# A change to a kernel

A Trainium2 kernel in raw Bass. Each change is traced through the code before it is run; then its result is given, and at the end why.

## The inputs

From the reference program:

~~~python
D_MODEL = 1024
BATCH = 1
SEQ = 128
DEPTH = 2
DEC_BATCH = 1
DEC_SEQ = 512
PAST_LEN = 128
GRID_W = 64
ROPE_BASE = 10000.0
EPS = 1e-6
Q_BLOCK = 128
DA_HEADS = 4
DA_DH = 64
DA_OUT = DA_HEADS * 2 * DA_DH
MLA_HEADS = 8
MLA_Q_RANK = 256
MLA_KV_RANK = 128
MLA_NOPE = 64
MLA_ROPE = 32
MLA_V = 64
MLA_OUT = MLA_HEADS * MLA_V
SWA_HEADS = 8
SWA_KV_HEADS = 2
SWA_DH = 64
WINDOW = 128
W_BLOCK = 128
SWA_OUT = SWA_HEADS * SWA_DH
IN_SIZES = (DA_OUT, DA_OUT, DA_OUT, MLA_Q_RANK, MLA_KV_RANK, MLA_ROPE,
            SWA_HEADS * SWA_DH, SWA_KV_HEADS * SWA_DH, SWA_KV_HEADS * SWA_DH)
IN_COLS = 3 * DA_OUT + MLA_Q_RANK + MLA_KV_RANK + MLA_ROPE + SWA_HEADS * SWA_DH + 2 * SWA_KV_HEADS * SWA_DH
N_EXPERTS = 16
EXPERT_FF = 1024
CAPACITY_FACTOR = 2
kernel_name = 'hybrid_flow_prefix_diffmla_swa_ec'
~~~

The reference program's inputs, by name, type and shape:

~~~text
x_prompt: float32 [1, 128, 1024]
x_sample: float32 [1, 512, 1024]
cache_da_k: float32 [1, 2, 128, 4, 128]
cache_da_v: float32 [1, 2, 128, 4, 128]
cache_mla_ckv: float32 [1, 2, 128, 128]
cache_mla_krope: float32 [1, 2, 128, 32]
cache_swa_k: float32 [1, 2, 128, 2, 64]
cache_swa_v: float32 [1, 2, 128, 2, 64]
c: float32 [1, 1024]
c_ctx: float32 [1024]
w_ada: float32 [2, 1024, 6144]
b_ada: float32 [2, 6144]
norm1: float32 [2, 1024]
norm2: float32 [2, 1024]
w_in: float32 [2, 1024, 2720]
da_lq1: float32 [2, 64]
da_lk1: float32 [2, 64]
da_lq2: float32 [2, 64]
da_lk2: float32 [2, 64]
da_subln: float32 [2, 128]
mla_q_norm: float32 [2, 256]
mla_w_qb: float32 [2, 256, 768]
mla_kv_norm: float32 [2, 128]
mla_w_kvb: float32 [2, 128, 1024]
swa_sink: float32 [2, 8]
w_gate: float32 [2, 1024, 3072]
w_br_da: float32 [2, 512, 1024]
w_br_mla: float32 [2, 512, 1024]
w_br_swa: float32 [2, 512, 1024]
w_o: float32 [2, 1024, 1024]
w_router: float32 [2, 1024, 16]
w_ff1: float32 [2, 16, 1024, 1024]
w_ff3: float32 [2, 16, 1024, 1024]
w_ff2: float32 [2, 16, 1024, 1024]
final_norm: float32 [1024]
~~~

## The kernel

This version passes the check below. Parts that the changes do not touch are left out, as marked.

~~~python
import math
from contextlib import ExitStack
import numpy as np
import concourse.bass as bass
from concourse import mybir
FP32 = mybir.dt.float32
FP32R = mybir.dt.float32r
ALU = mybir.AluOpType
ACT = mybir.ActivationFunctionType
AX = mybir.AxisListType
P = 128
D = 1024
KT = D // P
DEPTH = 2
NLAT, NPR, NCTX = 512, 128, 128
T = NLAT + NPR
TT = T // P
PRT = TT - 1
LT = NLAT // P
KEYS = NLAT + NCTX + NPR
KEY_TILES = KEYS // P
GRID_W = 64
ROPE_BASE = 10000.0
EPS = 1e-6
DA_H, DH = 4, 64
QR, KVR, MROPE, MNOPE, MV, MH = 256, 128, 32, 64, 64, 8
MQ = MNOPE + MROPE
SW_H, SW_KV = 8, 2
# ... lines 29 to 34 left out
NE, FF = 16, 1024
CAP_L, CAP_P = 2 * NLAT // NE, 2 * NPR // NE
CAP = CAP_L + CAP_P
PAIRS = NE // 2
SLOTS_P = NE * CAP_P
NEG = -1.0e30
# ... lines 41 to 46 left out
    at, out = 0, {}
    for name, width in parts:
# ... lines 49 to 51 left out
CONST, CONST_COLS = _layout([
    ("ident", P), ("ones", P), ("mask", 4 * P),
    ("iota", CAP_L), ("parts", 2), ("tok_id", LT), ("cos64", NLAT), ("sin64", NLAT), ("cos32", NLAT), ("sin32", NLAT)])
ROWS, NROWS = _layout([
    ("b_ada", 48), ("norm1", KT), ("norm2", KT), ("q_norm", 2), ("kv_norm", 1), ("subln", 1),
    ("final", KT), ("c", KT), ("c_ctx", KT), ("b_next", 16)])
def shape_constants():
# ... lines 59 to 66 left out
    before = np.where(p[None, :] >= p[:, None], 0.0, NEG)
    after = np.where(p[None, :] <= p[:, None], 0.0, NEG)
# ... lines 69 to 73 left out
    row, col = (tok // GRID_W).astype(np.float32), (tok % GRID_W).astype(np.float32)
# ... lines 75 to 91 left out
ADA_FIRST = 4
ADA = [(0, b) for b in range(12)] + [(1, b) for b in range(ADA_FIRST)] + [(1, b) for b in range(ADA_FIRST, 12)]
def chunk_plan():
    loads, frees, at = [], [], {}
    blocks = iter(range(len(ADA)))
    def block(l, kind, c0, width=512):
# ... lines 98 to 100 left out
    def dense(l, name, kind, c0, width=512):
        at[l, name] = len(loads)
# ... lines 103 to 124 left out
        for kind, width in (("qb", MH * MQ), ("kvb", MH * (MNOPE + MV))):
# ... lines 126 to 148 left out
def late_blocks(l):
    return range(10, 12 + ADA_FIRST) if l == 0 else range(22, 24)
# ... lines 151 to 154 left out
    at, out = 0, {}
# ... lines 156 to 159 left out
DA_N, SW_N, MLA_N = TT * DA_H, TT * SW_H, TT * MH
MLA_GROUPS = 3 * MH
SW_P = SW_H // 2
SW_PAIRS = TT * SW_P
PAIR_MM, PAIR_T, PAIR_O = 6, 6, 8
MM, _mm_dense = _turns([
# ... lines 166 to 172 stand in the diff
assert MM_LAYER % 2 == 0
# ... lines 174 to 180 stand in the diff
TR["combine_p"] = TR["cols_next"] + 1
T_LAYER = TR["combine_p"] + 1
OO, _o_dense = _turns([("da", DA_N), ("mla", MLA_GROUPS), ("sw", SW_PAIRS), ("pairs", 0)])
O_LAYER = _o_dense + PAIRS * PAIR_O
# ... lines 185 to 198 left out
    for t_, c_, (c0, width) in zip(turns, chunks, cols):
# ... lines 200 to 214 left out
    turn, place, c0, width = H_TILES[q]
# ... lines 216 to 238 left out
    p, o, at = {}, {}, 0
# ... lines 240 to 249 left out
            at += 1
    return p, o
# ... lines 252 to 260 stand in the diff
    ctx = ExitStack()
    with ctx:
# ... lines 263 to 274 left out
        ctx.enter_context(nc.sbuf_tensor("arena", [P, ARENA], FP32))
        place["end"] = 0
        def sem(name):
            return ctx.enter_context(nc.semaphore(name))
# ... lines 279 to 291 left out
        tmp = [sb(f"tmp{i}", [P, T]) for i in range(3)]
        rstd = tmp_r = sb("rstd", [P, T])
        dw_tmp = [rounded(f"dw_tmp{i}", "tmp2", i * HALF * P, [P, HALF, P]) for i in range(2)]
        const = sb("const", [P, CONST_COLS])
        rows = sb("rows", [NROWS, P])
        cols = sb("cols", [P, NROWS])
        mod = sb("mod", [P, 48, 2])
        gain = sb("gain", [P, 2, KT, 2])
        c_t = sb("c_t", [P, KT, 32])
        ada_sum = sb("ada_sum", [P, 512])
        silu_t = sb("silu_t", [P, 2 * KT])
        bc = sb("bc", [P, 4 * DH + SW_H + 2])
# ... lines 304 to 306 left out
        stat = sb("stat", [P, 64])
        wr = sb("wr", [P, KT, NE])
        pos_t = sb("pos_t", [P, TT, NE])
        aff = sb("aff", [P, TT, NE])
        def c_(name, rows_=slice(0, P)):
            lo, hi = CONST[name]
            return const[rows_, lo:hi]
# ... lines 314 to 316 left out
        def view(at, *shape):
            n = int(np.prod(shape))
            assert at + n <= SCRATCH, (at, shape)
            v = scratch[:, at:at + n]
            if len(shape) == 1:
                return v
            if len(shape) == 2:
                return v.rearrange("p (a b) -> p a b", b=shape[1])
            return v.rearrange("p (a b c) -> p a b c", b=shape[1], c=shape[2])
        ident = c_("ident")
        ones = c_("ones")
# ... lines 328 to 351 left out
        xe_p = view(0, KT, SLOTS_P)
# ... lines 353 to 355 left out
        x_hi = [rounded("xa_hi", "scratch", 6144, [P, KT, CAP]), rounded("xb_hi", "scratch", 7424, [P, KT, P])]
        x_lo = [rounded("xa_lo", "scratch", 6784, [P, KT, CAP]), rounded("xb_lo", "scratch", 8448, [P, KT, P])]
# ... lines 358 to 364 left out
        slot_of = view(14080, LT, PAIRS * 3)
# ... lines 366 to 369 left out
        x_rows, tokens = flat[:, 0:D], flat[:, 2 * D:2 * D + NLAT]
        hot_p = view(15104, NE, CAP_P)
        hotw_p = view(15360, NE, CAP_P)
        hotw_pt = view(15616, 2, P)
# ... lines 374 to 379 stand in the diff
        mm = [ctx.enter_context(nc.psum_tensor(f"mm{i}", [P, 1024], FP32)) for i in range(2)]
        tp = ctx.enter_context(nc.psum_tensor("tp", [P, 1024], FP32))
# ... lines 382 to 384 left out
        mm_full = [sem(f"mm{i}_full") for i in range(2)]
        mm_empty = [sem(f"mm{i}_empty") for i in range(2)]
        t_full, t_empty = sem("t_full"), sem("t_empty")
# ... lines 388 to 390 left out
        small_in, ctx_kin, ctx_vin, sw_vin, wr_in = (sem("small_in"), sem("ctx_kin"), sem("ctx_vin"),
                                                     sem("sw_vin"), sem("wr_in"))
# ... lines 393 to 396 left out
        sq0_ready, sq0_used = sem("sq0_ready"), sem("sq0_used")
        last_sq, last_even, last_odd = sem("last_sq"), sem("last_even"), sem("last_odd")
        sq_ready, sq_used, var_ready, r0_ready = sem("sq_ready"), sem("sq_used"), sem("var_ready"), sem("r0_ready")
        scaled, h_ready = sem("scaled"), sem("h_ready")
        da_roped, da_kctx_sent, nm_ready, p_mixed = (sem("da_roped"), sem("da_ctx_done"), sem("nm_ready"),
# ... lines 402 to 410 left out
        mg_hi_ready, mg_ready = sem("mg_hi_ready"), sem("mg_ready")
# ... lines 412 to 419 stand in the diff
        dw_hi_ready, dw_ready, dw_used = sem("dw_hi_ready"), sem("dw_ready"), sem("dw_used")
# ... lines 421 to 426 stand in the diff
        pool_waited = sem("pool_waited")
# ... lines 428 to 444 left out
        def wait_mm_full(eng, l, j, e=None):
            eng.wait_ge(mm_full[j % 2], mm_count(l, j, e))
        def wait_mm_empty(eng, l, j, e=None):
            eng.wait_ge(mm_empty[j % 2], mm_count(l, j, e))
        def wait_mm_read(eng, l, j, e=None):
            eng.wait_ge(mm_empty[j % 2], mm_count(l, j, e) + 1)
        def wait_t_full(eng, l, j, e=None):
            eng.wait_ge(t_full, t_count(l, j, e))
        def wait_t_empty(eng, l, j, e=None):
            eng.wait_ge(t_empty, t_count(l, j, e))
# ... lines 455 to 473 left out
        def sw_slot(u, what, m=0, n=1):
            lo = 10 * (u % 4) + 2 * ("max", "neg", "sum", "sink", "weight").index(what) + m
            return stat[:, lo:lo + n]
# ... lines 477 to 505 left out
        def ada_plan(l, g):
            begin, copied, turned, kept = [[[] for _ in range(KT)] for _ in range(4)]
# ... lines 508 to 602 left out
        def _(pool):
# ... lines 604 to 608 left out
            for l in range(DEPTH):
# ... lines 610 to 612 left out
                def ada_consumed(blocks):
                    for n in blocks:
                        pool.wait_ge(ada_full, n + 1)
                        pool.sem_inc(chunks_free, 2)
# ... lines 617 to 652 left out
                for u in range(SW_PAIRS):
                    width = len(sw_tiles(u // SW_P)[0]) * P
                    pool.wait_ge(sw_weight, l * SW_PAIRS + u + 1)
                    for m in range(2):
                        last = pool.tensor_scalar(sw_p[u % 3][m][:, 0:width], sw_p[u % 3][m][:, 0:width],
                                                  sw_slot(u, "weight", m), 1.0, ALU.mult, ALU.mult)
                    last.then_inc(sw_scaled, 1)
                for mb in range(2):
                    ada_consumed(gate_blocks(l, 2, mb))
# ... lines 662 to 668 stand in the diff
                    pool.indirect_dma_start(x_rows, None, a["h_rows"], bass.IndirectOffsetOnAxis(slot_row, 0))\
                        .then_inc(x_rows_in, 16)
                def pair(e, last_pair=False):
                    for n in range(PAIR_CHUNKS):
                        pool.wait_ge(w_ready, pair_part(l, e, n * UNITS + UNITS - 1))
                        pool.sem_inc(chunks_free, 1)
                        if n == after(SLOTS_AT) + 1 and not last_pair:
                            fetch(e + 1)
                pool.wait_ge(rows_stored, 16 * LT * (l + 1))
                pool.dma_start(tokens, a["const"][:, CONST_COLS:]).then_inc(tokens_in, 16)
# ... lines 679 to 688 left out
        def _(pe):
# ... lines 690 to 704 left out
            def norm_of_x(l, turn, n):
                pe.wait_ge(sum_ready, n)
                wait_mm_empty(pe, l, turn)
                for lo, hi in ((0, 512), (512, T)):
                    last = pe.matmul(mm[turn % 2][:, lo:hi], ones, tmp[2][:, lo:hi], start=True, stop=True)
                last.then_inc(mm_full[turn % 2], 1)
            def norm_sum(l, turn, sq0, tiles):
                wait_mm_empty(pe, l, turn)
                for k in range(tiles):
                    pe.wait_ge(sq_ready, l * PER_LAYER["sq_ready"] + (sq0 + k + 1))
                    for lo, hi in ((0, 512), (512, T)):
                        last = pe.matmul(mm[turn % 2][:, lo:hi], ones, tmp[k % 2][:, lo:hi],
                                         start=(k == 0), stop=(k == tiles - 1))
                    last.then_inc(sq_used if k < tiles - 1 else mm_full[turn % 2], 1)
            def wait_chunks(l, i, n, e=None):
                for c in range(i, i + n):
# ... lines 721 to 728 stand in the diff
                    wait_chunk(pe, i)
                    for kk in range(HALF):
                        last = pe.matmul(oo[n % 2][32 * kk:32 * (kk + 1), 0:512], c_t[:, half * HALF + kk, :],
                                         chunk(i)[:, kk, :], start=(half == 0), stop=(half == 1),
                                         tile_position=(0, 32 * kk))
                last.then_inc(ada_full, 1)
            def ada_turn(n):
                pe.wait_ge(ada_read, n + 1)
                for m in range(4):
# ... lines 738 to 743 stand in the diff
                out = h_out(j)
# ... lines 745 to 824 left out
            for l in range(DEPTH):
# ... lines 826 to 1065 left out
                def sw_turned():
                    pe.wait_ge(o_lo_ready, l * PER_LAYER["o_lo"] + 8)
                    wait_o_read(pe, l, OO["sw"] + SW_PAIRS - 2)
                    wait_o_read(pe, l, OO["sw"] + SW_PAIRS - 1)
# ... lines 1070 to 1074 left out
                def find_slots(turn, e, of):
                    pe.wait_ge(hot_ready, l * PAIRS + of + 1)
                    wait_t_empty(pe, l, turn, e)
                    for t in range(LT):
# ... lines 1079 to 1119 stand in the diff
                    last = pe.transpose(tp[:, t * NE:(t + 1) * NE], cum_e[0:NE, t * P:(t + 1) * P], ident[0:NE, 0:NE])
                last.then_inc(t_full, 1)
                find_slots(TR["slots"], None, 0)
                pe.wait_ge(hotp_ready, l + 1)
                wait_t_read(pe, l, TR["h_tok"] + TT - 1)
                for g in range(2):
# ... lines 1126 to 1131 left out
                    last.then_inc(mm_full[j % 2], 1)
# ... lines 1133 to 1246 left out
        def _(act):
            def copy(out, in_, scale=1.0):
                return act.activation(out, in_, ACT.Copy, scale=scale)
            def squares_of_x(ready, used, used0, tile_ready):
                for k in range(KT):
                    if k >= 3:
                        act.wait_ge(used, used0 + k - 2)
                    tile_ready(k)
                    act.activation(tmp[k % 2 if k else 2][:, :], x[:, k, :], ACT.Square).then_inc(ready, 1)
            def load_log():
                act.activation(stat[0:1, 62:63], const[0:1, 0:1], ACT.Ln)
            def first_rstd(l, n):
                act.wait_ge(var_ready, l * PER_LAYER["var_ready"] + (n + 1))
# ... lines 1260 to 1271 stand in the diff
                    u = 2 * q + half
                    if q > 0:
# ... lines 1274 to 1279 left out
            def ada_copy(n):
                act.wait_ge(ada_full, n + 1)
                if n >= 1:
                    act.wait_ge(ada_turned, n)
                copy(ada_sum[:, :], oo[n % 2][:, :]).then_inc(ada_read, 1)
# ... lines 1285 to 1316 left out
            def exps(l, i, j, out, width, sum_at):
                act.wait_ge(nm_ready, l * NM_LAYER + (i + 1))
                wait_mm_full(act, l, j)
                act.activation(out, mm[j % 2][:, 0:width], ACT.Exp, bias=stat[:, sum_at:sum_at + 1],
                               accum_out=stat[:, sum_at + 16:sum_at + 17])
            for l in range(DEPTH):
                if l == 0:
                    act.wait_ge(cols_ready, 1)
                    lo, hi = ROWS["c"][0], ROWS["c_ctx"][1]
                    act.activation(silu_t[:, :], cols[:, lo:hi], ACT.Exp, scale=-1.0).then_inc(silu_e, 1)
                if l == 0:
# ... lines 1328 to 1330 left out
                    ada_copy(1)
                load_log()
                first_rstd(l, 0)
                act.wait_ge(lam_e, l + 1)
                act.activation(lam[:, 2:4], lam[:, 0:2], ACT.Exp).then_inc(lam_e_done, 1)
# ... lines 1336 to 1342 stand in the diff
                act.drain()
                act.wait_ge(x_spilled, l * 16 + 16)
                for k in range(KT):
                    copy(h_hi[:, k, :], h[:, k, :]).then_inc(h_hi_ready, 1)
                for t in range(TT):
                    j = MM["da_v"] + t
                    wait_mm_full(act, l, j)
                    copy(da_v[:, t if t < LT else PRT + 1, :], mm[j % 2][:, 0:512]).then_inc(mm_empty[j % 2], 1)
                for m in range(4):
# ... lines 1352 to 1354 left out
                    copy(da_q[:, m, :], h_out(j), DH ** -0.5).then_inc(mm_empty[j % 2], 1)
# ... lines 1356 to 1376 left out
                def da_exps(i):
                    maps, _ = da_maps(i)
                    for m in range(2):
                        wait_mm_read(act, l, MM["da_s"] + 2 * i + m)
                        act.activation(maps[m], maps[m], ACT.Exp, bias=da_slot(i, "neg", m), scale=-1.0,
                                       accum_out=da_slot(i, "sum", m))
# ... lines 1383 to 1488 left out
                copy(sw_vraw, h_out(j)).then_inc(mm_empty[j % 2], 1)
                wait_t_full(act, l, TR["sw_vt"])
                copy(sw_v[:, 0:LT, :], tp[:, 0:NLAT].rearrange("p (t c) -> p t c", c=P))
                copy(sw_v[:, PRT + 1, :], tp[:, NLAT:T]).then_inc(t_empty, 1)
                wait_t_read(act, l, TR["sw_vt"])
                act.dma_start(a["new_swa_v"][0, l].rearrange("t h d -> t (h d)"), sw_v[:, PRT + 1, :]).then_inc(v_sent, 16)
                wait_t_full(act, l, TR["sw_new"])
                act.wait_ge(new_sent, l * NEW_STORES * 16 + 48)
                copy(new_out[:, 0:P], tp[:, 0:P]).then_inc(t_empty, 1)
                wait_t_read(act, l, TR["sw_new"])
                act.dma_start(a["new_swa_k"][0, l].rearrange("t h d -> t (h d)"), new_out[:, 0:P]).then_inc(new_sent, 16)
# ... lines 1500 to 1511 stand in the diff
                def sw_turn_even(u):
                    width = len(sw_tiles(u // SW_P)[0]) * P
                    wait_t_full(act, l, TR["sw"] + u)
                    copy(pt[:, 0, 0:width], tp[:, 0:width]).then_inc(t_empty, 1)
                for s in range(SW_PAIRS + 2):
# ... lines 1517 to 1522 left out
                wait_o_full(act, l, OO["sw"] + SW_PAIRS - 1)
                hi_of_tile(l, H_AT["sw_gate"] + 1, (0,))
                wait_o_read(act, l, OO["sw"] + SW_PAIRS - 2)
                wait_o_read(act, l, OO["sw"] + SW_PAIRS - 1)
# ... lines 1527 to 1532 left out
                    wait_mm_read(act, l, MM["o"] + k)
# ... lines 1534 to 1562 stand in the diff
                        m = UNITS * n + u
# ... lines 1564 to 1606 left out
                def pair(e, before=None, last_pair=False):
                    for n in range(2, PAIR_CHUNKS if last_pair else PAIR_CHUNKS + 2):
# ... lines 1609 to 1630 left out
                        if n == 21:
# ... lines 1632 to 1637 stand in the diff
                with act.Fori(1, PAIRS - 1) as e:
                    act.activation(stat[0:1, 62:63], const[0:1, 0:1], ACT.Silu)
                    pair(e, e - 1)
                pair(PAIRS - 1, PAIRS - 2, True)
                outputs(BO, PAIRS - 1, True)
                if l + 1 < DEPTH:
                    wait_t_full(act, l, TR["cols_next"])
                    copy(cols[:, :], tp[:, 0:NROWS]).then_inc(t_empty, 1)
                    act.drain()
                    act.sem_inc(cols_ready, 1)
                for k in range(KT):
                    if k == 2:
                        act.wait_ge(ye_stored, 32 * PAIRS * l + (32 * PAIRS + 32))
# ... lines 1651 to 1664 left out
        def _(dve):
            def tt(out, in0, in1, op):
                return dve.tensor_tensor(out, in0, in1, op)
            def ts(out, in0, s1, op0, s2=None, op1=None):
                if op1 is None:
                    return dve.tensor_scalar(out, in0, s1, None, op0)
                return dve.tensor_scalar(out, in0, s1, s2, op0, op1)
            def stt(out, in0, s, in1, op0, op1):
                return dve.scalar_tensor_tensor(out=out, in0=in0, scalar=s, in1=in1, op0=op0, op1=op1)
            groups = ((0, NLAT, 0), (NLAT, T, 1))
            def refine_rstd(l, turn, n, width, meanwhile=None):
                wait_mm_full(dve, l, turn)
                ts(tmp[2][:, :], mm[turn % 2][:, 0:T], 1.0 / width, ALU.mult, EPS, ALU.add).then_inc(var_ready, 1)
                dve.drain()
                dve.sem_inc(mm_empty[turn % 2], 1)
                if meanwhile is not None:
                    meanwhile()
                dve.wait_ge(r0_ready, l * PER_LAYER["r0_ready"] + (n + 1))
                tt(tmp[2][:, :], tmp[2][:, :], rstd[:, :], ALU.mult)
                dve.drain()
                tt(tmp[2][:, :], tmp[2][:, :], rstd[:, :], ALU.mult)
                dve.drain()
                ts(tmp[2][:, :], tmp[2][:, :], -0.5, ALU.mult, 1.5, ALU.add)
# ... lines 1688 to 1698 stand in the diff
                    for lo, hi, g in groups:
                        last = stt(h[:, k, lo:hi], x[:, k, lo:hi], gain[:, n, k, g:g + 1], rstd[:, lo:hi],
                                   ALU.mult, ALU.mult)
                    last.then_inc(scaled, 1)
# ... lines 1703 to 1716 left out
            def ada_keep(n):
                b = ADA[n][1]
                row = (ROWS["b_next"] if ADA[n][0] > 0 and b < ADA_FIRST else ROWS["b_ada"])[0] + 4 * b
                dve.wait_ge(ada_turned, n + 1)
                tt(mod[:, 4 * b:4 * b + 4, :], oo[n % 2][:, 0:8].rearrange("p (m g) -> p m g", g=2),
                   cols[:, row:row + 4].unsqueeze(2).to_broadcast([P, 4, 2]), ALU.add).then_inc(ada_done, 1)
# ... lines 1723 to 1753 left out
            def merge(l, g, turn, first, q0, turned=None, beside=None, first_halves=(0, 1)):
                _, _, _, kept = ada_plan(l, g)
# ... lines 1756 to 1789 left out
            for l in range(DEPTH):
# ... lines 1791 to 1806 left out
                def lambdas():
# ... lines 1808 to 1811 left out
                    dve.tensor_reduce(lam[:, 0:2], bc[:, 0:4 * DH].rearrange("p (g d) -> p g d", g=2)[:, :, 0:DH],
                                      AX.X, ALU.add).then_inc(lam_e, 1)
                    if l > 0:
                        dve.wait_ge(cols_ready, l + 1)
# ... lines 1816 to 1822 stand in the diff
                if l == 0:
                    ada_keep(2)
                    ada_keep(3)
# ... lines 1826 to 2000 left out
                sinks = bc[:, 4 * DH:4 * DH + SW_H]
                ts(stat[:, 48:56], sinks, -1.0, ALU.mult)
                dve.drain()
                def sw_maxima(u):
                    t, p = divmod(u, SW_P)
                    tiles, at = sw_tiles(t)
                    width = len(tiles) * P
                    j = MM["sw_s"] + u
                    lo = CONST["mask"][0] + at
# ... lines 2010 to 2024 stand in the diff
                    dve.drain()
                    dve.reciprocal(sw_slot(u, "weight", 0, 2), sw_slot(u, "weight", 0, 2)).then_inc(sw_weight, 1)
                def sw_turn_odd(u):
                    width = len(sw_tiles(u // SW_P)[0]) * P
                    wait_t_full(dve, l, TR["sw"] + u)
                    dve.tensor_copy(pt[:, 1, 0:width], tp[:, 512:512 + width]).then_inc(sw_turned_odd, 1)
                def sw_keep(u):
                    t, p = divmod(u, SW_P)
                    o = OO["sw"] + u
                    wait_o_full(dve, l, o)
                    dve.tensor_copy(sw_q[:, p, t * P:(t + 1) * P], oo[o % 2][:, 0:P]).then_inc(o_empty[o % 2], 1)
# ... lines 2036 to 2045 stand in the diff
                        sw_keep(s - 3)
                dve.drain()
                dve.sem_inc(small_free, 1)
                lo_of_tile(l, H_AT["sw_gate"] + 1, (0,))
# ... lines 2050 to 2055 stand in the diff
                    j = MM["o"] + m
                    if m + 1 < KT:
                        lo_of_tile(l, H_AT["o"] + m + 1)
                    wait_mm_full(dve, l, j)
                    for lo, hi, g in groups:
                        last = stt(x[:, m, lo:hi], h_out(j)[:, lo:hi], mod[:, 16 + m, g:g + 1], x[:, m, lo:hi],
# ... lines 2062 to 2088 stand in the diff
                dve.tensor_reduce(stat[:, 0:TT], aff[:, :, :], AX.X, ALU.add)
                dve.drain()
                dve.reciprocal(stat[:, 0:TT], stat[:, 0:TT])
                dve.drain()
                tt(aff[:, :, :], aff[:, :, :], stat[:, 0:TT].unsqueeze(2).to_broadcast([P, TT, NE]), ALU.mult)\
                    .then_inc(aff_ready, 1)
                dve.drain()
# ... lines 2096 to 2117 stand in the diff
                    dve.tensor_tensor_scan(cum_e[e16, lo:hi], ones_e[e16, lo:hi], mask_e[e16, lo:hi], 0.0,
# ... lines 2119 to 2124 stand in the diff
                def f(v):
# ... lines 2126 to 2294 left out
~~~

## The check

Each version is built for the chip and then run in the instruction-level simulator with its race detector on. The run must end, and the outputs must be finite and agree with the reference within bounds. A version can fail by a data race, a semaphore race, a deadlock, NaN or inf, wrong values, a read of memory that it has not written, or a refusal by the build. The simulator fills memory that was never written with NaN and refuses most reads of bytes that still belong to an earlier tile. The race detector takes semaphore waits and drains, with what follows from them, as order. Queue order serves between TensorE's matmuls and transposes, except in the row-tile case below; on another engine it does not order a compute instruction's write after an earlier compute instruction's read, whatever the distance. It also counts as data races, when nothing orders them, two engines on one PSUM bank and 32-partition quadrant, reads included; two matmuls from different row tiles of one tiling mode into one bank and quadrant; and two Pool instructions in which different Q7 cores both read or both write the same 16 partitions, the cores being counted from each operand's start partition. A wait on an engine's compute instruction covers its earlier compute instructions. Most reads of SBUF or PSUM bytes last written under another tensor's name are refused, padding included.

## Change 1, to the kernel above

~~~diff
--- before.py
+++ after.py
@@ -166,7 +166,7 @@
     ("norm1", 1), ("da_v", TT), ("da_q", 4), ("da_k", 4), ("da_s", 2 * DA_N),
     ("da_out", 16), ("mla_in", 10), ("mla_v", KEY_TILES),
     ("mla_heads", MLA_N + 2 * MH), ("mla_out", 16), ("sw_kv", 2),
-    ("sw_s", SW_PAIRS), ("sw_out", 16), ("o", 8), ("norm2", 1), ("router", 1), ("gather_p", 2),
+    ("sw_s", SW_PAIRS), ("sw_out", 16), ("o", 8), ("norm2", 1), ("late", 1), ("gather_p", 2),
     ("pairs", 0)])
 MM_LAYER = _mm_dense + PAIRS * PAIR_MM
 MM_USES = [(MM_LAYER + 1) // 2, MM_LAYER // 2]
@@ -174,7 +174,7 @@
 T_BEFORE = TT + 1
 TR, _t_dense = _turns([
     ("da_ctx", 1), ("da_new", 1), ("da", DA_N + TT), ("mla_ctx", 1), ("mla_new", 1),
-    ("mla", MLA_N), ("sw_ctx", 1), ("sw_vt", 1), ("sw_new", 1), ("sw", SW_PAIRS), ("aff", 1), ("h_tok", TT),
+    ("mla", MLA_N), ("sw_ctx", 1), ("sw_vt", 1), ("sw_new", 1), ("sw", SW_PAIRS), ("raw", 1), ("lg_t", 1), ("aff", 1), ("h_tok", TT),
     ("pos", 1), ("slots", 1), ("hot_p", 1), ("rows", 1), ("pairs", 0)])
 T_AF0, T_AF1, T_SLOTS, T_BF0, T_BF1, T_GATHER = [TR["pairs"] + n for n in range(PAIR_T)]
 TR["cols_next"] = _t_dense + PAIRS * PAIR_T - 2
@@ -252,9 +252,9 @@
 DA_TP, DA_TO = t_order(DA_N, DA_H, False)
 NEW_STORES = 4
 SMALL_LOADS = [16, 31]
-NM_LAYER = MLA_N + SW_N
+NM_LAYER = MLA_N + SW_PAIRS
 PER_LAYER = {
-    "sq_ready": KT + 3, "sq_used": KT, "var_ready": 4, "r0_ready": 4,
+    "sq_ready": KT + 3, "sq_used": KT - 1, "var_ready": 4, "r0_ready": 4,
     "scaled": 2 * KT, "h_ready": 2 * KT, "o_hi": TT + 8, "o_lo": 8, "branch": 3 * KT,
 }
 def build(nc, a):
@@ -374,6 +374,8 @@
         ROWS_OF = (CAP, P)
         LAT_OF = (slice(0, CAP_L), slice(P - CAP_L, P))
         PR_OF = (slice(CAP_L, CAP), slice(0, CAP_P))
+        wrg = view(2560, 2, KT, NE)
+        lb_e = stat[:, 10:12]
         lgt_e, work_e, mask_e = view(9472, T), view(10112, T), view(10752, T)
         cum_e = view(11392, T)
         ones_e, top8 = view(12032, T), view(12672, 8)
@@ -412,8 +414,8 @@
         c_normed, kr_ready, mq_roped = sem("c_normed"), sem("kr_ready"), sem("mq_roped")
         ml_weight, ml_scaled = sem("ml_weight"), sem("ml_scaled")
         sw_kready, sw_roped = sem("sw_kready"), sem("sw_roped")
-        sw_sink_in, sw_summed, sw_weight, sw_scaled, sw_turned_odd = (
-            sem("sw_sink_in"), sem("sw_summed"), sem("sw_weight"), sem("sw_scaled"), sem("sw_turned_odd"))
+        sw_summed, sw_weight, sw_scaled, sw_turned_odd = (
+            sem("sw_summed"), sem("sw_weight"), sem("sw_scaled"), sem("sw_turned_odd"))
         x_ready, sum_ready = sem("x_ready"), sem("sum_ready")
         x_spilled, x_back = sem("x_spilled"), [sem(f"x_back{i}") for i in range(2)]
         h_hi_ready, h_lo_ready = sem("h_hi_ready"), sem("h_lo_ready")
@@ -421,6 +423,7 @@
         ada_full, ada_read, ada_turned, ada_done = (sem("ada_full"), sem("ada_read"), sem("ada_turned"),
                                                     sem("ada_done"))
         lg_ready, lg_e, aff_ready, pos_ready = sem("lg_ready"), sem("lg_e"), sem("aff_ready"), sem("pos_ready")
+        wrg_ready, rstd_ready, lgt_ready = sem("wrg_ready"), sem("rstd_ready"), sem("lgt_ready")
         hotp_ready, hot_ready = sem("hotp_ready"), sem("hot_ready")
         rows_stored, tokens_in, slots_ready, x_rows_in = (sem("rows_stored"), sem("tokens_in"), sem("slots_ready"),
                                                           sem("x_rows_in"))
@@ -662,7 +665,16 @@
                     consumed(branch_turn(MM["sw_out"], 4 * mb + 3), 3)
                 consumed(MM["o"] + 3, 2)
                 consumed(MM["o"] + 7, 2)
-                ada_consumed(late_blocks(l))
+                late = list(late_blocks(l))
+                ada_consumed(late[:1])
+                pool.wait_ge(rstd_ready, l + 1)
+                for k in range(KT):
+                    pool.tensor_tensor(h[:, k, :], x[:, k, :], rstd[:, :], ALU.mult).then_inc(scaled, 1)
+                    if k == 1:
+                        ada_consumed(late[1:2])
+                    if k == 4:
+                        ada_consumed(late[2:3])
+                ada_consumed(late[3:])
                 def fetch(of):
                     pool.wait_ge(slots_ready, l * PAIRS + of + 1)
                     pool.sem_inc(pool_waited, 1)
@@ -721,8 +733,10 @@
                     wait_chunk(pe, c, e)
             def weight(i, k, c0, c1):
                 return chunk(i + k // HALF)[:, k % HALF, c0:c1]
-            def ada_begin(n):
-                if n >= 2:
+            def ada_begin(n, late=False):
+                if late:
+                    pe.wait_ge(ada_read, n - 1)
+                elif n >= 2:
                     pe.wait_ge(ada_done, n - 1)
                 for half in range(2):
                     i = AT["ada", n] + half
@@ -738,6 +752,17 @@
                     last = pe.matmul(oo[n % 2][:, 2 * m:2 * m + 2], ada_sum[:, m * P:(m + 1) * P], c_("parts"),
                                      start=(m == 0), stop=(m == 3), skip_group_check=True)
                 last.then_inc(ada_turned, 1)
+            def ada_turn_late(l, n):
+                late = late_blocks(l)
+                i, j = n - late[0], MM["late"]
+                pe.wait_ge(ada_read, n + 1)
+                if i == 0:
+                    wait_mm_empty(pe, l, j)
+                for m in range(4):
+                    at = 8 * i + 2 * m
+                    last = pe.matmul(mm[j % 2][:, at:at + 2], ada_sum[:, m * P:(m + 1) * P], c_("parts"),
+                                     start=(at == 0), stop=(at == 8 * len(late) - 2), skip_group_check=True)
+                last.then_inc(mm_full[j % 2] if n == late[-1] else ada_turned, 1)
             def product_part(l, q, k0, k1, before=None):
                 j, c, c0, width = h_tile(l, q)
                 a_hi, a_lo = (h_hi, h_lo) if q < H_AT["o"] else (mg_hi, mg_lo)
@@ -1079,41 +1104,53 @@
                         last = pe.matmul(tp[:, 0:3], hot[:, t, :, :].rearrange("p a s -> p (a s)"),
                                          slot_of[:, t, bass.ds(3 * of, 3)], start=(t == 0), stop=(t == LT - 1))
                     last.then_inc(t_full, 1)
+                def raw_logits(k):
+                    wait_mm_read(pe, l, MM["o"] + k)
+                    for lo, hi, g in ((0, NLAT, 0), (NLAT, T, 1)):
+                        pe.matmul(tp[0:NE, lo:hi], wrg[:, g, k, :], x[:, k, lo:hi], start=(k == 0),
+                                  stop=(k == KT - 1 and g == 0), skip_group_check=True)
+                    return pe.matmul(tp[0:NE, T:T + 2], wr[:, k, :], mod[:, 24 + k, :], start=False, stop=(k == KT - 1),
+                                     skip_group_check=True)
                 late = list(late_blocks(l))
-                ada_begin(late[0])
-                norm_of_x(l, MM["norm2"], l + 2)
-                ada_turn(late[0])
-                ada_begin(late[1])
-                if len(late) > 2:
-                    ada_begin(late[2])
-                ada_turn(late[1])
-                pe.wait_ge(wr_in, l * 16 + 16)
-                j = MM["router"]
+                pe.wait_ge(wrg_ready, l + 1)
+                wait_t_empty(pe, l, TR["raw"])
+                for k in range(3):
+                    raw_logits(k)
+                j = MM["norm2"]
                 wait_mm_empty(pe, l, j)
-                for k in range(KT):
-                    pe.wait_ge(h_ready, l * 2 * KT + (KT + k + 1))
-                    for t in range(TT):
-                        last = pe.matmul(mm[j % 2][:, t * NE:(t + 1) * NE], h[:, k, t * P:(t + 1) * P], wr[:, k, :],
-                                         start=(k == 0 and t == 0), stop=(k == KT - 1 and t == TT - 1),
-                                         skip_group_check=True)
+                pe.wait_ge(sum_ready, l + 2)
+                pe.wait_ge(sq_ready, l * PER_LAYER["sq_ready"] + 3 + KT)
+                for part in (tmp[2], tmp[1]):
+                    for lo, hi in ((0, 512), (512, T)):
+                        last = pe.matmul(mm[j % 2][:, lo:hi], ones, part[:, lo:hi], start=(part is tmp[2]),
+                                         stop=(part is tmp[1]))
                 last.then_inc(mm_full[j % 2], 1)
-                if len(late) > 2:
-                    ada_turn(late[2])
+                ada_begin(late[0], True)
+                for k in range(3, KT):
+                    last = raw_logits(k)
+                last.then_inc(t_full, 1)
+                ada_turn_late(l, late[0])
+                pe.wait_ge(lgt_ready, l + 1)
+                wait_t_empty(pe, l, TR["lg_t"])
+                for t in range(TT):
+                    last = pe.transpose(tp[:, t * NE:(t + 1) * NE], lgt_e[0:NE, t * P:(t + 1) * P], ident[0:NE, 0:NE])
+                last.then_inc(t_full, 1)
+                ada_begin(late[1], True)
                 pe.wait_ge(aff_ready, l + 1)
                 wait_t_empty(pe, l, TR["aff"])
                 for t in range(TT):
                     last = pe.transpose(tp[0:NE, t * P:(t + 1) * P], aff[:, t, :], ident)
                 last.then_inc(t_full, 1)
+                for n in late[2:]:
+                    ada_begin(n, True)
+                    ada_turn_late(l, n - 1)
+                ada_turn_late(l, late[-1])
+                pe.wait_ge(h_ready, l * 2 * KT + 2 * KT)
                 for t in range(TT):
                     wait_t_empty(pe, l, TR["h_tok"] + t)
                     for k in range(KT):
                         last = pe.transpose(tp[:, k * P:(k + 1) * P], h[:, k, t * P:(t + 1) * P], ident)
                     last.then_inc(t_full, 1)
-                    if t < len(late) - 3:
-                        ada_begin(late[t + 3])
-                    if 1 <= t < len(late) - 2:
-                        ada_turn(late[t + 2])
-                pe.wait_ge(ada_done, late[-1] + 1)
                 pe.wait_ge(pos_ready, l + 1)
                 wait_t_empty(pe, l, TR["pos"])
                 for t in range(TT):
@@ -1260,12 +1297,12 @@
                 act.activation(rstd[:, :], tmp[2][:, :], ACT.Ln)
                 act.drain()
                 act.activation(rstd[:, :], rstd[:, :], ACT.Exp, scale=-0.5).then_inc(r0_ready, 1)
-            def shifts(l, n, shift):
-                for k in range(KT):
-                    act.wait_ge(scaled, l * PER_LAYER["scaled"] + (n * KT + k + 1))
-                    act.activation(h[:, k, 0:NLAT], h[:, k, 0:NLAT], ACT.Identity, bias=mod[:, shift + k, 0:1])
-                    act.activation(h[:, k, NLAT:T], h[:, k, NLAT:T], ACT.Identity, bias=mod[:, shift + k, 1:2])\
-                        .then_inc(h_ready, 1)
+            def shift_of(l, n, k, scales=(1.0, 1.0)):
+                act.wait_ge(scaled, l * PER_LAYER["scaled"] + (n * KT + k + 1))
+                for lo, hi, g in ((0, NLAT, 0), (NLAT, T, 1)):
+                    last = act.activation(h[:, k, lo:hi], h[:, k, lo:hi], ACT.Identity,
+                                          bias=mod[:, 24 * n + k, g:g + 1], scale=scales[g])
+                last.then_inc(h_ready, 1)
             def hi_of_tile(l, q, halves=(0, 1)):
                 _, c, c0, width = h_tile(l, q)
                 for half in halves:
@@ -1336,7 +1373,8 @@
                 if l == 0:
                     ada_copy(2)
                     ada_copy(3)
-                shifts(l, 0, 0)
+                for k in range(KT):
+                    shift_of(l, 0, k)
                 wait_t_full(act, l, TR["da_ctx"])
                 copy(da_k[:, :, NLAT:T], tp[:, 0:512].rearrange("p (m t) -> p m t", m=4)).then_inc(t_empty, 1)
                 hi_of_tile(l, 0)
@@ -1500,12 +1538,13 @@
                 def sw_exps(u):
                     width = len(sw_tiles(u // SW_P)[0]) * P
                     j = MM["sw_s"] + u
+                    act.wait_ge(nm_ready, l * NM_LAYER + (MLA_N + u + 1))
                     for m in range(2):
-                        act.wait_ge(nm_ready, l * NM_LAYER + (MLA_N + 2 * u + m + 1))
+                        hd = 2 * (u % SW_P) + m
                         act.activation(sw_p[u % 3][m][:, 0:width], mm[j % 2][:, m * 512:m * 512 + width], ACT.Exp,
-                                       bias=sw_slot(u, "neg", m), accum_out=sw_slot(u, "sum", m))
-                    act.wait_ge(sw_sink_in, l * SW_PAIRS + u + 1)
-                    act.activation(sw_slot(u, "sink", 0, 2), sw_slot(u, "sink", 0, 2), ACT.Exp)
+                                       bias=sw_slot(u, "neg", m), scale=-1.0, accum_out=sw_slot(u, "sum", m))
+                        act.activation(sw_slot(u, "sink", m), sw_slot(u, "neg", m), ACT.Exp,
+                                       bias=bc[:, 4 * DH + hd:4 * DH + hd + 1])
                     act.drain()
                     act.sem_inc(mm_empty[j % 2], 1)
                     act.sem_inc(sw_summed, 1)
@@ -1534,29 +1573,21 @@
                 squares_of_x(sq_ready, sq_used, l * PER_LAYER["sq_used"] + 1, o_tile)
                 late = list(late_blocks(l))
                 load_log()
+                first_rstd(l, 3)
                 ada_copy(late[0])
-                first_rstd(l, 3)
-                ada_copy(late[1])
-                shifts(l, 1, 24)
-                if len(late) > 2:
-                    ada_copy(late[2])
                 act.wait_ge(lg_ready, l + 1)
                 act.activation(aff[:, :, :], aff[:, :, :], ACT.Exp).then_inc(lg_e, 1)
+                ada_copy(late[1])
+                for k in range(KT):
+                    shift_of(l, 1, k, [gain[:, 1, k, g:g + 1] for g in range(2)])
+                    if k % 2 and k // 2 < len(late) - 2:
+                        ada_copy(late[2 + k // 2])
                 for t in range(TT):
                     wait_t_full(act, l, TR["h_tok"] + t)
                     copy(tok[:, t, :], tp[:, :]).then_inc(t_empty, 1)
-                    if t < len(late) - 3:
-                        ada_copy(late[t + 3])
                     if t < LT:
                         act.drain()
                         act.dma_start(a["h_rows"][t * P:(t + 1) * P, :], tok[:, t, :]).then_inc(rows_stored, 16)
-                for g in range(2):
-                    j = MM["gather_p"] + g
-                    wait_mm_full(act, l, j)
-                    copy(xe_p[:, 4 * g:4 * g + 4, :],
-                         mm[j % 2][:, :].rearrange("p (k s) -> p k s", k=4)).then_inc(mm_empty[j % 2], 1)
-                wait_t_full(act, l, TR["hot_p"])
-                copy(hotw_pt.rearrange("p g s -> p (g s)"), tp[:, 0:2 * P]).then_inc(t_empty, 1)
                 def hi_of_chunk(n, e, last_pair=False):
                     i = AT[l, "pairs"] + n
                     for u in range(UNITS):
@@ -1632,6 +1663,13 @@
                             outputs(AO, e, last_pair)
                 hi_of_chunk(0, 0)
                 hi_of_chunk(1, 0)
+                for g in range(2):
+                    j = MM["gather_p"] + g
+                    wait_mm_full(act, l, j)
+                    copy(xe_p[:, 4 * g:4 * g + 4, :],
+                         mm[j % 2][:, :].rearrange("p (k s) -> p k s", k=4)).then_inc(mm_empty[j % 2], 1)
+                wait_t_full(act, l, TR["hot_p"])
+                copy(hotw_pt.rearrange("p g s -> p (g s)"), tp[:, 0:2 * P]).then_inc(t_empty, 1)
                 hi_of_tokens(TR["rows"], None)
                 hi_of_prompt(0)
                 pair(0)
@@ -1688,11 +1726,11 @@
                 dve.drain()
                 tt(rstd[:, :], rstd[:, :], tmp[2][:, :], ALU.mult)
                 dve.drain()
-            def add_squares(k, ready, ready0, used):
+            def add_squares(k, ready, ready0, used, last):
                 dve.wait_ge(ready, ready0 + k + 1)
                 tt(tmp[2][:, :], tmp[2][:, :], tmp[k % 2][:, :], ALU.add).then_inc(used, 1)
                 dve.drain()
-                if k == KT - 1:
+                if k == last:
                     dve.sem_inc(sum_ready, 1)
             def scale_h(n):
                 for k in range(KT):
@@ -1816,7 +1854,7 @@
                         make_gain(0, "norm1")
                 if l == 0:
                     for k in range(1, KT):
-                        add_squares(k, sq0_ready, 0, sq0_used)
+                        add_squares(k, sq0_ready, 0, sq0_used, KT - 1)
                     ada_keep(0)
                     ada_keep(1)
                 refine_rstd(l, MM["norm1"], 0, D, lambdas)
@@ -2010,15 +2048,12 @@
                     wait_mm_full(dve, l, j)
                     for m in range(2):
                         s_ = mm[j % 2][:, m * 512:m * 512 + width]
-                        dve.tensor_tensor_reduce(out=s_, in0=s_, in1=const[:, lo:lo + width], op0=ALU.add, op1=ALU.max,
-                                                 scale=1.0, scalar=NEG, accum_out=sw_slot(u, "max", m))
-                        dve.drain()
                         hd = 2 * p + m
-                        stt(sw_slot(u, "neg", m), sw_slot(u, "max", m), -1.0, stat[:, 48 + hd:49 + hd],
-                            ALU.mult, ALU.min).then_inc(nm_ready, 1)
+                        dve.tensor_tensor_reduce(out=s_, in0=s_, in1=const[:, lo:lo + width], op0=ALU.add, op1=ALU.min,
+                                                 scale=-1.0, scalar=stat[:, 48 + hd:49 + hd],
+                                                 accum_out=sw_slot(u, "neg", m))
                     dve.drain()
-                    tt(sw_slot(u, "sink", 0, 2), sinks[:, 2 * p:2 * p + 2], sw_slot(u, "neg", 0, 2), ALU.add)\
-                        .then_inc(sw_sink_in, 1)
+                    dve.sem_inc(nm_ready, 1)
                 def sw_weights(u):
                     dve.wait_ge(sw_summed, l * SW_PAIRS + u + 1)
                     tt(sw_slot(u, "weight", 0, 2), sw_slot(u, "sum", 0, 2), sw_slot(u, "sink", 0, 2), ALU.add)
@@ -2036,10 +2071,10 @@
                 for s in range(SW_PAIRS + 3):
                     if s < SW_PAIRS:
                         sw_maxima(s)
+                    if 1 <= s <= SW_PAIRS:
+                        sw_weights(s - 1)
                     if 2 <= s < SW_PAIRS + 2:
                         sw_turn_odd(s - 2)
-                    if s < SW_PAIRS:
-                        sw_weights(s)
                     if s == SW_PAIRS - 2:
                         lo_of_tile(l, H_AT["sw_gate"])
                     if s >= 3:
@@ -2050,6 +2085,11 @@
                 lo_of_out(l, 2, sw_q)
                 merge(l, 2, MM["sw_out"], False, H_AT["sw_gate"], first_halves=(1,))
                 make_gain(1, "norm2")
+                dve.wait_ge(wr_in, l * 16 + 16)
+                for g in range(2):
+                    last = tt(wrg[:, g, :, :], wr[:, :, :], gain[:, 1, :, g].unsqueeze(2).to_broadcast([P, KT, NE]),
+                              ALU.mult)
+                last.then_inc(wrg_ready, 1)
                 for m in range(KT):
                     if m in (0, 2):
                         dve.wait_ge(x_back[m // 2], l * 16 + 16)
@@ -2062,27 +2102,32 @@
                                    ALU.mult, ALU.add)
                     last.then_inc(mm_empty[j % 2], 1)
                     if m >= 2:
-                        add_squares(m - 1, sq_ready, l * PER_LAYER["sq_ready"] + 3, sq_used)
-                add_squares(KT - 1, sq_ready, l * PER_LAYER["sq_ready"] + 3, sq_used)
+                        add_squares(m - 1, sq_ready, l * PER_LAYER["sq_ready"] + 3, sq_used, KT - 2)
                 dve.sem_inc(x_ready, 1)
-                late = list(late_blocks(l))
-                refine_rstd(l, MM["norm2"], 3, D, lambda: ada_keep(late[0]))
-                scale_h(1)
-                ada_keep(late[1])
-                for v in (x_hi[1], x_lo[1]):
-                    dve.memset(v[:, :, CAP_P:P - CAP_L].bitcast(FP32), 0.0)
                 e16 = slice(0, NE)
-                dve.memset(ones_e[e16, :], 1.0)
-                for t in range(LT):
-                    at = slot_of[:, t, :].rearrange("p (e c) -> p e c", c=3)
-                    dve.tensor_copy(at[:, :, 0:1], c_("tok_id")[:, t:t + 1].unsqueeze(1).to_broadcast([P, PAIRS, 1]))
-                j = MM["router"]
-                wait_mm_full(dve, l, j)
-                lg = mm[j % 2][:, 0:TT * NE].rearrange("p (t e) -> p t e", e=NE)
+                def constants():
+                    for v in (x_hi[1], x_lo[1]):
+                        dve.memset(v[:, :, CAP_P:P - CAP_L].bitcast(FP32), 0.0)
+                    dve.memset(ones_e[e16, :], 1.0)
+                    for t in range(LT):
+                        at = slot_of[:, t, :].rearrange("p (e c) -> p e c", c=3)
+                        dve.tensor_copy(at[:, :, 0:1],
+                                        c_("tok_id")[:, t:t + 1].unsqueeze(1).to_broadcast([P, PAIRS, 1]))
+                refine_rstd(l, MM["norm2"], 3, D, constants)
+                dve.sem_inc(rstd_ready, 1)
+                wait_t_full(dve, l, TR["raw"])
+                dve.tensor_copy(lb_e[e16, :], tp[e16, T:T + 2])
+                tt(lgt_e[e16, :], tp[e16, 0:T], rstd[e16, :], ALU.mult).then_inc(t_empty, 1)
+                dve.drain()
+                for lo, hi, g in groups:
+                    last = ts(lgt_e[e16, lo:hi], lgt_e[e16, lo:hi], lb_e[e16, g:g + 1], ALU.add)
+                last.then_inc(lgt_ready, 1)
+                wait_t_full(dve, l, TR["lg_t"])
+                lg = tp[:, 0:TT * NE].rearrange("p (t e) -> p t e", e=NE)
                 dve.tensor_reduce(stat[:, 0:TT], lg, AX.X, ALU.max)
                 dve.drain()
                 tt(aff[:, :, :], lg, stat[:, 0:TT].unsqueeze(2).to_broadcast([P, TT, NE]), ALU.subtract)\
-                    .then_inc(mm_empty[j % 2], 1)
+                    .then_inc(t_empty, 1)
                 dve.drain()
                 dve.sem_inc(lg_ready, 1)
                 dve.wait_ge(lg_e, l + 1)
@@ -2096,22 +2141,16 @@
                 for t in range(LT):
                     at = slot_of[:, t, :].rearrange("p (e c) -> p e c", c=3)
                     dve.tensor_copy(at[:, :, 1:3], aff[:, t, :].rearrange("p (e c) -> p e c", c=2))
-                if len(late) > 2:
-                    ada_keep(late[2])
                 dve.wait_ge(v_sent, l * 32 + 32)
                 wait_t_full(dve, l, TR["aff"])
                 dve.tensor_copy(work_e[e16, :], tp[e16, 0:T]).then_inc(t_empty, 1)
                 dve.drain()
                 for lo, hi, rounds in ((0, NLAT, CAP_L // 8), (NLAT, T, CAP_P // 8)):
                     for n in range(rounds):
-                        if hi == NLAT and n in (4, 7) and len(late) > 2:
-                            ada_keep(late[3 if n == 4 else 4])
                         dve.max(top8[e16, :], work_e[e16, lo:hi])
                         dve.drain()
                         dve.match_replace(work_e[e16, lo:hi], top8[e16, :], work_e[e16, lo:hi], -1.0)
                         dve.drain()
-                if len(late) > 2:
-                    ada_keep(late[5])
                 ts(mask_e[e16, :], work_e[e16, :], 0.0, ALU.is_lt)
                 dve.drain()
                 for lo, hi, _ in groups:
@@ -2119,6 +2158,18 @@
                                            ALU.mult, ALU.add)
                 dve.drain()
                 tt(cum_e[e16, :], cum_e[e16, :], mask_e[e16, :], ALU.mult).then_inc(pos_ready, 1)
+                j = MM["late"]
+                wait_mm_full(dve, l, j)
+                dve.sem_inc(ada_turned, 1)
+                kept = [(40, ROWS["b_ada"][0] + 40, 8)] + [(0, ROWS["b_next"][0], 16)] * (l + 1 < DEPTH)
+                at = 0
+                for to, row, width in kept:
+                    tt(mod[:, to:to + width, :], mm[j % 2][:, 2 * at:2 * (at + width)].rearrange("p (m g) -> p m g", g=2),
+                       cols[:, row:row + width].unsqueeze(2).to_broadcast([P, width, 2]), ALU.add)\
+                        .then_inc(ada_done, width // 4)
+                    at += width
+                dve.drain()
+                dve.sem_inc(mm_empty[j % 2], 1)
                 wait_t_full(dve, l, TR["pos"])
                 dve.tensor_copy(pos_t[:, :, :], tp[:, 0:TT * NE].rearrange("p (t e) -> p t e", e=NE)).then_inc(t_empty, 1)
                 dve.drain()
~~~

### Trace

**Step 1. Inventory.**
- MM table: "router" becomes "late", still one turn. TR table: "raw" and "lg_t" precede "aff". NM_LAYER becomes MLA_N + SW_PAIRS, and sq_used per layer becomes 7.
- New views: wrg at scratch 2560..2815, lb_e = stat[:,10:12]. New semaphores: wrg_ready, rstd_ready, lgt_ready. sw_sink_in goes.
- Pool: eight multiplies h = x*rstd, each incrementing scaled, mixed with ada_consumed.
- PE: ada_begin(late), ada_turn_late into mm, raw_logits into tp, norm2 sum in two parts, transposes of lgt_e.
- ACT: shift_of with a gain scale, sw_exps with scale -1 and the sink exp, gather and hot_p copies moved after two hi_of_chunk calls.
- DVE: add_squares stops at k=6, sw_maxima fused, sw_weights one step later, wrg, constants(), logits from tp, mod kept from "late".

**Step 2. Squares.** With m=2..7, add_squares runs for k=1..6, six increments of sq_used. squares_of_x starts from `sq_used*l + 1`, so one earlier increment exists: 7 per layer, matching. ACT k=7 writes tmp[1] after waiting used0+5, which is the add of k=5, the last reader of tmp[1]. The sum is announced at k=6. PE waits sum_ready l+2 and sq_ready 11l+11, so both tmp[2] and tmp[1] are final. Each bank gets start on tmp[2] and accumulation on tmp[1]. The total of eight squares is kept.

**Step 3. Raw logits in tp.** Does the bias column survive? At k=0, 0:512 starts bank 0 and 512:640 starts bank 1. The Trainium skill's PSUM page says a first matmul clears the bits of the whole bank in the written quadrants. Columns 640:642 with start=False therefore overwrite at k=0 and add for k=1..7. All are on partitions 0..15. The result is x·(wr*gain), and mod[24+k]·wr in the last two columns. Multiplying by rstd and adding lb_e gives the old logits exactly up to rounding. Group g=0 maps to latent, g=1 to prompt in both places.

**Step 4. Are the operands ready?** PE waits wrg_ready, posted on the second wrg write after `dve.wait_ge(wr_in, ...)`; that covers wr and earlier mod writes. Blocks 10 up are late, so mod 24..31 (blocks 6, 7) are earlier. x tile k is covered by `wait_mm_read(pe, l, MM["o"] + k)`. tp's last odd-half reader is DVE, before wrg_ready; the even-half reader is in t_empty. wrg reads gain directly after `make_gain(1, "norm2")`. That function's body is left out, so a closing drain in it is not visible. What occupies scratch 2560..2815 during the "o" products is also left out.

**Step 5. DVE on the logits.** `lb_e` is copied and then lgt_e written with t_empty on the second, which covers the first. A drain precedes the bias add. lb_e on stat 10:12 is the "max" slot of u%4=1, which `sw_maxima` no longer writes. lgt_e 9472..10111 begins where x_lo[1] (8448+1024) ends and stops where work_e starts. The five [16,128] transposes fill tp columns 0..79. DVE reduces and subtracts, then increments t_empty before aff is transposed. Turns go raw, lg_t, aff: one full and one empty each.

**Step 6. Late ada blocks, layer 0, n=10..15.** ada_begin(10) waits ada_read 9, not ada_done. Could DVE still be reading oo[0] of block 8? make_gain needs blocks 8 and 9 and precedes wrg_ready, which PE has passed. ada_begin(12) waits ada_read 11; the late turn of 10 goes to mm, so the copied oo[0] is free. At the end PE has waited ada_read 16, so oo is free for the pairs without the removed ada_done wait.
Columns at=8i+2m run 0..46, with start only at 0; the others find clear bits. DVE keeps 0:16 as mod 40..47 and 16:48 as mod 0..15. ada_done rises 2+4=6 in layer 0 and 2 in layer 1. Both agree.

**Step 7. Two engines increment ada_turned.** PE posts for 10..14 and DVE once after mm_full of block 15. ACT's copy of 16 waits 16, and PE's next increment needs that copy through ada_read 17. DVE's increment is ordered on both sides. Likewise scaled: Pool's eight follow rstd_ready, and DVE's next eight follow ACT's h_ready work.

**Step 8. Is there a cycle Pool–PE–ACT?** Pool does k=0,1 and waits ada_full 12. PE begins 11 after lgt_ready and the lg_t transposes, needing no h. Pool k=2..4 then waits ada_full 13: PE needs aff_ready, which needs lg_e; ACT does that exp before its shift loop. ACT copies 12 at k=1, 13 at k=3, 14 at k=5, 15 at k=7. PE's turn of 14 needs Pool k=5, released by begin(12), already issued. Block 15 needs k=7, before Pool's wait on 13..15. Layer 1 has only 22 and 23, with empty slices after. DVE waits for "late" after posting pos_ready; nothing above depends on it. It drains.

**Step 9. Pool's operands.** h, x and rstd are SBUF at partition 0, so each core keeps its own 16 partitions. rstd_ready follows refine_rstd's final drain, and DVE had waited r0_ready from ACT and mm_full of norm2 from PE. Thus earlier users of h are covered as far as shown. ACT then gives h*gain + mod[24+k], with h_ready once per k, sixteen per layer.

**Step 10. Sliding window.** The reduce writes -(s+mask) and a minimum starting at -sink: -max(max, sink). ACT's exp(-out+neg) is the old value, and exp(neg+sink) is the sink term. One nm_ready per pair matches MLA_N+u+1. DVE drains before it. The in-place output has one PSUM input. bc is freed after sw_weights(last) has waited sw_summed, which follows ACT's drain.
Delay of weights: step s runs maxima(s), weights(s-1), turn_odd(s-2). weights(s-1) rewrites slot (s-5)%4, whose Pool read precedes t_full of s-5, waited by the earlier turn. ACT's turn_even(s-2) needs weights(s-2), done at step s-1. PE's order is left out; scores(s) before transposes(s-2) fits both loops.

**Step 11. constants() and moved copies.** constants() runs after mm_full of norm2, so PE's "o" reads and ACT's squares are past. The work_e write still waits v_sent. The gather copies only follow two chunk conversions, whose own waits are left out; those conversions already ran before any pair work. mm turns: norm2, late, gather_p, gather_p+1 alternate banks, each waiting on its own empty count. DVE drains before late's mm_empty.

**Step 12. Weighing.** No printed line gives a fault. The riskiest new access is wrg's read of gain straight after make_gain, where the closing drain would be in unseen lines; the placement at scratch 2560 comes next. Of the visible new accesses, Pool's write of h is riskiest, and is closed by `dve.sem_inc(rstd_ready, 1)` after the drained refinement. The forecast is a pass, with a data race as the main alternative.

Verdict before the run: it passes the check (chance of passing: 77 in 100).

### Result

The version passed the check. It also gave the right result on a Trainium2 chip.

## Why change 1 passed

A near version failed with a data race:

~~~text
PsumBankConflict: PSUM bank conflict (core 0): DVE READ(mm1) and the earlier PE WRITE(mm1) both use PSUM bank 2, partitions 0-31, and nothing orders them: the earlier instruction is PE instruction #4372 and engine DVE is only synchronized with PE instructions through #4368.
Prior Instruction I-6907 :  PE Matmult out=[dt.float32@mm1_set+46:[[1024, 128], [1, 2]]] in=[dt.float32@const_78_set+832:[[2886, 128], [1, 2]], dt.float32@ada_sum_84_set+384:[[512, 128], [1, 128]]] start_tensor_calc=False stop_tensor_calc=True tile_size=(128, 128) tile_position=(0, 0)  update:S[ada_turned]++1
[cut]
~~~

From that version to this one:

~~~diff
--- before.py
+++ after.py
@@ -763,7 +763,5 @@
                     last = pe.matmul(mm[j % 2][:, at:at + 2], ada_sum[:, m * P:(m + 1) * P], c_("parts"),
                                      start=(at == 0), stop=(at == 8 * len(late) - 2), skip_group_check=True)
-                last.then_inc(ada_turned, 1)
-                if n == late[-1]:
-                    pe.sem_inc(mm_full[j % 2], 1)
+                last.then_inc(mm_full[j % 2] if n == late[-1] else ada_turned, 1)
             def product_part(l, q, k0, k1, before=None):
                 j, c, c0, width = h_tile(l, q)
@@ -2163,4 +2161,5 @@
                 j = MM["late"]
                 wait_mm_full(dve, l, j)
+                dve.sem_inc(ada_turned, 1)
                 kept = [(40, ROWS["b_ada"][0] + 40, 8)] + [(0, ROWS["b_next"][0], 16)] * (l + 1 < DEPTH)
                 at = 0
~~~

The easiest place to break is the hand-over of the "late" PSUM tile from PE to DVE. Six blocks in layer 0 put 48 columns in `mm[j % 2]`; the last matmul, `at` = 46, must be complete before DVE reads them for `mod`. Here `last.then_inc(mm_full[j % 2] if n == late[-1] else ada_turned, 1)` puts the increment on that matmul, and `wait_mm_full(dve, l, j)` waits for it.

The near version gave that matmul `ada_turned` and posted `mm_full` by a separate `pe.sem_inc(mm_full[j % 2], 1)`. Its message names the matmul at `mm1_set+46`, PE instruction #4372, while DVE is synchronized only through #4368. The PSUM page of the Trainium skill gives the rule: a sequencer instruction waits only for dispatch of the earlier ones, so the increment belongs on the producing matmul.

One increment then serves two consumers. `dve.sem_inc(ada_turned, 1)` after the wait supplies the count that PE no longer posts. In layer 0 PE brings `ada_turned` to 15 with block 14, DVE makes it 16, and `ada_copy(16)` waits for 16. PE's next increment needs `ada_read` 17, which follows that copy, so the two engines' increments are ordered.

The trace in hindsight. The forecast was right. Step 7 came nearest: it checked who increments `ada_turned` and in which order, and its 16 and 17 recount correctly. It took "after mm_full of block 15" as given and never asked whether that increment sits on the matmul or on a sequencer instruction, which is the point the near version's run turns on. Step 12 ranked other accesses as riskiest. Step 4 left open the closing drain of `make_gain` and who holds scratch 2560..2815; step 6 rested on the unseen body of `make_gain` for blocks 8 and 9; step 10 left PE's order open. The pass settles these for the simulator's check.

To carry over. When a change hands a PSUM result from TensorE to another engine, check that the semaphore increment is attached to the last matmul, or to a later matmul or transpose, and not to a following `pe.sem_inc` with no drain or covering wait between. If that matmul's increment had another consumer, recount that semaphore and the order of its increments.
